# A change to a kernel

A Trainium2 kernel in raw Bass. Each change is traced through the code before it is run; then its result is given, and at the end why.

## The inputs

From the reference program:

~~~python
D_MODEL = 1024
BATCH = 1
SEQ = 512
DEPTH = 1
A_HEADS = 8
A_HEAD_DIM = 64
A_WIDTH = A_HEADS * A_HEAD_DIM
Q_LORA_RANK = 256
IDX_HEADS = 4
IDX_DIM = 64
TOPK_MAX = 256
Q_BLOCK = 128
B_WIDTH = 512
B_EXPAND = 128
B_HEADS = B_WIDTH // B_EXPAND
B_HEAD_V = B_WIDTH // B_HEADS
CHUNK = 16
D_FF = 4 * D_MODEL
EPS = 1e-6
COL_SIZES = (Q_LORA_RANK, A_WIDTH, A_WIDTH, IDX_DIM, IDX_HEADS,
             B_WIDTH, B_WIDTH, B_WIDTH, B_WIDTH, D_MODEL, D_MODEL)
D_IN = sum(COL_SIZES)
kernel_name = 'hybrid_dsa_hgrn2_gated_block'
_drawn_inputs = setup_inputs
def setup_inputs(seed: int = 0) -> dict:
    key = jax.random.key(seed)
    ks = jax.random.split(key, 24)
    f32 = jnp.float32
    def nrm(k, shape, fan_in):
        return jax.random.normal(k, shape, f32) * (fan_in ** -0.5)
    def gain(k, shape):
        return 1.0 + 0.05 * jax.random.normal(k, shape, f32)
    def bias(k, shape, s=0.01):
        return s * jax.random.normal(k, shape, f32)
    return {
        'x': jax.random.normal(ks[0], (BATCH, SEQ, D_MODEL), f32),
        'c': jax.random.normal(ks[1], (BATCH, D_MODEL), f32),
        'w_ada': nrm(ks[2], (DEPTH, D_MODEL, 6 * D_MODEL), D_MODEL),
        'b_ada': bias(ks[3], (DEPTH, 6 * D_MODEL), 0.02),
        'norm1_g': gain(ks[4], (DEPTH, D_MODEL)),
        'w_in': nrm(ks[5], (DEPTH, D_MODEL, D_IN), D_MODEL),
        'q_lat_norm_g': gain(ks[6], (DEPTH, Q_LORA_RANK)),
        'w_uq': nrm(ks[7], (DEPTH, Q_LORA_RANK, A_WIDTH), Q_LORA_RANK),
        'w_uq_idx': nrm(ks[8], (DEPTH, Q_LORA_RANK, IDX_HEADS * IDX_DIM), Q_LORA_RANK),
        'q_norm_g': gain(ks[9], (DEPTH, A_HEAD_DIM)),
        'k_norm_g': gain(ks[10], (DEPTH, A_HEAD_DIM)),
        'k_idx_norm_g': gain(ks[11], (DEPTH, IDX_DIM)),
        'hgrn_lb': 0.5 * jax.random.normal(ks[12], (DEPTH + 1, B_WIDTH), f32),
        'hgrn_o_norm_g': gain(ks[13], (DEPTH, B_WIDTH)),
        'w_proj_a': nrm(ks[14], (DEPTH, A_WIDTH, D_MODEL), A_WIDTH),
        'w_proj_b': nrm(ks[15], (DEPTH, B_WIDTH, D_MODEL), B_WIDTH),
        'w_out': nrm(ks[16], (DEPTH, D_MODEL, D_MODEL), D_MODEL),
        'norm2_g': gain(ks[17], (DEPTH, D_MODEL)),
        'w_mlp1': nrm(ks[18], (DEPTH, D_MODEL, D_FF), D_MODEL),
        'b_mlp1': bias(ks[19], (DEPTH, D_FF)),
        'w_mlp2': nrm(ks[20], (DEPTH, D_FF, D_MODEL), D_FF),
        'b_mlp2': bias(ks[21], (DEPTH, D_MODEL)),
    }
def setup_inputs(seed=0):
    import zlib
    import numpy as np
    out = dict(_drawn_inputs(seed))
    spreads = {}
    factors = {'norm1_g': 3.087,
     'q_lat_norm_g': 7.025,
     'q_norm_g': 8.0,
     'k_norm_g': 8.0,
     'k_idx_norm_g': 7.707,
     'hgrn_lb': 5.504,
     'hgrn_o_norm_g': 4.594,
     'b_mlp1': 25.038,
     'b_mlp2': 199.248,
     'norm2_g': 4.742}
    for name, (base, spread) in spreads.items():
        noise = np.random.default_rng([zlib.crc32(name.encode()), seed]).standard_normal(out[name].shape)
        drawn = base * np.exp(spread * noise) if base else spread * noise
        out[name] = __import__('jax').numpy.asarray(drawn.astype(out[name].dtype))
    for name, factor in factors.items():
        out[name] = (out[name] * factor).astype(out[name].dtype)
    return out
~~~

## The kernel

This version passes the check below. Parts that the changes do not touch are left out, as marked.

~~~python
from contextlib import ExitStack
import concourse.bass as bass
from concourse import mybir
F32 = mybir.dt.float32
F32R = mybir.dt.float32r
I8 = mybir.dt.int8
ALU = mybir.AluOpType
ACT = mybir.ActivationFunctionType
AXES = mybir.AxisListType
P = 128
WS = 4
EPS = 1e-6
# ... lines 13 to 16 left out
KC, TB, RC, AC, BH, IH, MH = 8, 4, 2, 4, 4, 4, 16
T, D, R, AW, HD, BW = 512, 1024, 256, 512, 64, 512
# ... lines 19 to 22 left out
assert (KC * P, TB * P, RC * P, AC * P, BH * P, 2 * HD, TOPK) == (D, T, R, AW, BW, P, P)
V_G1, V_G2, V_QG = 8, 16, 24
V_B1 = 26
V_B2 = V_B1 + 2 * MH
# ... lines 27 to 32 left out
N_COL = V_KIG + 8
# ... lines 34 to 37 left out
U_1 = [U_O + KC, U_O + KC + 2 * MH]
U_2 = [u + MH for u in U_1]
N_UNITS = U_2[1] + MH
def hybrid_block(nc, xt, c, cols, ada_t, w_units, out):
    groups = [0] * U_UQ + [4] + [1] * (N_UNITS - U_B)
    for n in U_2:
        groups[n:n + MH] = [0] * MH
# ... lines 45 to 48 left out
    E_1 = [E_O + KC, E_O + 2 * KC + MH]
    E_2 = [e + MH for e in E_1]
# ... lines 51 to 53 left out
    with ExitStack() as ctx:
# ... lines 55 to 72 left out
        u_hi = place("u_hi", RB, [P, MH, T], F32R)
# ... lines 74 to 84 left out
        u_lo = place("u_lo", RA, [P, MH, T], F32R)
        RL = 168 * KB
        XR = 207 * KB
        kw = place("kw", RL, [P, T])
        lat_hi = place("lat_hi", RL + 4 * KB, [P, RC, T], F32R)
        lat_lo = place("lat_lo", RL + 8 * KB, [P, RC, T], F32R)
        kiT = place("kiT", RL + 12 * KB, [P, T])
        qiT = place("qiT", RL + 16 * KB, [P, RC, T])
        sq = place("sq", RL + 20 * KB, [P, 2, T])
# ... lines 94 to 125 left out
        def tile_forms(name, homes):
            return [[(x, place(f"{name}_hi{i}_{x}", o, [P, w, HF], F32R),
                      place(f"{name}_lo{i}_{x}", o + KB * w, [P, w, HF], F32R),
                      place(f"{name}_raw{i}_{x}", o + KB * w, [P, w, HF])) for x, o, w in home]
                    for i, home in enumerate(homes)]
        whole = lambda o: [(0, o, 3)]
        tx = [tile_forms("tx", [whole(o * KB) for o in (182, 188, 194, 207, 160, 176, 213)]
                         + [[(0, 219 * KB, 1), (1, 166 * KB, 1), (2, 200 * KB, 1)]]),
              tile_forms("ty", [whole(o * KB) for o in (176, 182, 188, 194, 160, 207, 213, 64)])]
        t1_raw = place("t1_raw", RA, [P, MH, T])
        wf_home = [24 * KB, 16 * KB, 72 * KB]
        wf_hi = [place(f"wf_hi{i}", o, [P, 7, 2 * P], F32R) for i, o in enumerate(wf_home)]
        wf_home = [40 * KB, 32 * KB, 80 * KB]
        wf_lo = [place(f"wf_lo{i}", o, [P, 7, 2 * P], F32R) for i, o in enumerate(wf_home)]
        wf_raw = [place(f"wf_raw{i}", o, [P, 7, 2 * P]) for i, o in enumerate(wf_home)]
        wf_a = place("wf_a", RA + 38 * KB, [P, 2, 2 * P])
        wf_b = place("wf_b", XR + 12 * KB, [P, 2, 2 * P])
        wf_s = place("wf_s", RL + 4 * KB, [P, 4, 2 * P])
        part = place("part", RL, [P, 2, 2, HF])
        part_n = [place("part_n0", 200 * KB + 3072 + 480, [P, HF]), place("part_n1", RL + 4 * KB, [P, HF])]
        RC_ = 200 * KB
        ident = place("ident", RC_, [P, P])
        ones = place("ones", RC_ + 512, [P, P])
        twins = place("twins", RC_ + 1024, [P, P])
        causal = place("causal", RC_ + 1536, [P, P])
        col = place("col", RC_ + 2048, [P, N_COL])
        mod = place("mod", RC_ + 3072, [P, 6 * KC])
        sc = place("sc", RC_ + 3072 + 192, [P, 64])
        wi_nat = place("wi_nat", RC_ + 3072 + 448, [P, TB, IH])
        top8 = place("top8", RC_ + 3072 + 512, [P, 3, 8])
        smx = place("smx", RC_ + 3072 + 608, [P, 3, AH, TB])
        lvl_mask = place("lvl_mask", RC_ + 3072 + 992, [P, 7, P], I8)
        A1, LBC, OML, XRS, LRS, KRS, LEPS = (sc[:, 0:8], sc[:, 8:12], sc[:, 12:16], sc[:, 16:20], sc[:, 20:24],
                                             sc[:, 24:28], sc[:, 28:32])
        GQK = sc[:, 32:33]
        EPSC = sc[:, 33:34]
        LBD = sc[:, 34:38]
        A2 = sc[:, 40:48]
        ORS = sc[:, 56:60]
        GB2 = sc[:, 48:56]
        KIG = col[0:HD, V_KIG:V_KIG + 1]
        SHIFT1, SCALE1, GATE1, SHIFT2, SCALE2, GATE2 = (mod[:, 8 * i:8 * i + 8] for i in range(6))
        bank = [ctx.enter_context(nc.psum_tensor(f"bank{i}", [P, T], F32)) for i in range(8)]
        def sem(name):
            return ctx.enter_context(nc.semaphore(name))
        c_loaded, col_loaded = sem("c_loaded"), sem("col_loaded")
        c_spread, cs_ready, cact_ready = sem("c_spread"), sem("cs_ready"), sem("cact_ready")
        x_loaded = [sem(f"x_loaded{i}") for i in range(KC // 2)]
        ada_loaded = [sem(f"ada_loaded{i}") for i in range(NR)]
        ada_used = sem("ada_used")
        ada2_loaded, ada2_used = [sem("ada2_loaded_even"), sem("ada2_loaded_odd")], sem("ada2_used")
        w_loaded = [sem(f"w_loaded{i}") for i in range(WS)]
        hi_ready, lo_ready = sem("hi_ready"), sem("lo_ready")
        ones_ready, consts_ready, consts_step = sem("ones_ready"), sem("consts_ready"), sem("consts_step")
        dve_own, act_own = sem("dve_own"), sem("act_own")
        lb_ready, gqk_ready = sem("lb_ready"), sem("gqk_ready")
        xsq_ready, xsq_added, xsq_summed, xroot_ready, xspread = (
            sem("xsq_ready"), sem("xsq_added"), sem("xsq_summed"), sem("xroot_ready"), sem("xspread"))
# ... lines 184 to 189 stand in the diff
        lat_summed, lat_root = sem("lat_summed"), sem("lat_root")
        qi_done, qi_taken, v_unit, v_ready = sem("qi_done"), sem("qi_taken"), sem("v_unit"), sem("v_ready")
        qsq_ready, qsq_summed, q_rooted, q_ready = (sem("qsq_ready"), sem("qsq_summed"), sem("q_rooted"),
                                                    sem("q_ready"))
        sq_ready, sq_summed, rt_ready, rt_used = (sem("sq_ready"), sem("sq_summed"), sem("rt_ready"),
                                                  sem("rt_used"))
        mod_ready = sem("mod_ready")
        t_ready, t_hi, t_lo = sem("t_ready"), sem("t_hi"), sem("t_lo")
        group_done, lin_evac = sem("group_done"), sem("lin_evac")
        wi_turned, wi_ready = sem("wi_turned"), sem("wi_ready")
        score_done, rel_ready, rel_used = sem("score_done"), sem("rel_ready"), sem("rel_used")
        i_done = sem("i_done")
        hg_sig, f_ready, k_ready, e_ready, silu_ready = (sem("hg_sig"), sem("f_ready"), sem("k_ready"),
                                                         sem("e_ready"), sem("silu_ready"))
        lvl_ready, lvl_done, lvl_taken = sem("lvl_ready"), sem("lvl_done"), sem("lvl_taken")
        ks_ready, ks_turned, kn_ready, kv_done, s_ready, o_done = (
            sem("ks_ready"), sem("ks_turned"), sem("kn_ready"), sem("kv_done"), sem("s_ready"),
            sem("o_done"))
        on_ready, o_turned = sem("on_ready"), sem("o_turned")
        osq_ready, osq_summed, ort_ready, o_ready, obhi_ready, ob_ready = (
            sem("osq_ready"), sem("osq_summed"), sem("ort_ready"), sem("o_ready"), sem("obhi_ready"),
            sem("ob_ready"))
        logit_done, logit_masked, exp_done, prob_ready = (
            sem("logit_done"), sem("logit_masked"), sem("exp_done"), sem("prob_ready"))
        prob_turned, probT_ready, pv_done, oahi_ready, oa_ready = (
            sem("prob_turned"), sem("probT_ready"), sem("pv_done"), sem("oahi_ready"), sem("oa_ready"))
        sqo_ready, sqo_added, orow_summed, orow_ready, orow_spread = (
            sem("sqo_ready"), sem("sqo_added"), sem("orow_summed"), sem("orow_ready"), sem("orow_spread"))
        proj_taken = sem("proj_taken")
        out_half, half_evac = sem("out_half"), sem("half_evac")
        sigb_ready = sem("sigb_ready")
        sum_ready, mh_ready, merged_ready = sem("sum_ready"), sem("mh_ready"), sem("merged_ready")
        u_hi_ready = sem("u_hi_ready")
        tform_ready, tform_hi, pair_ready = sem("tform_ready"), sem("tform_hi"), sem("pair_ready")
        gb_ready, bias_ready = sem("gb_ready"), sem("bias_ready")
        wsum_ready, wform_ready, wform_hi = sem("wsum_ready"), sem("wform_ready"), sem("wform_hi")
        quad_done, bank_done, p1_ready = sem("quad_done"), sem("bank_done"), sem("p1_ready")
        out_written, tail_written = sem("out_written"), sem("tail_written")
        assert G[U_1[0]] % 2 == 0 and G[U_1[1]] % 2 == 0
        block = ctx.enter_context(nc.Block())
        ds = bass.ds
        OFF_Q = [P * b * (b + 1) // 2 for b in range(TB)]
        OFF_K = [0, 512, 896, 1152]
        PAIRS = AH // 2
        SCORE_BANK = [7, 0, 1, 2]
        V_BANK = 3
        Q_BANK = [0, 1, 7, 2]
        ADA_PAIR = [0, 0, 3, 6, 8]
        U_F = U_B + 2 * BH
        def hg_slot(which, h):
            return {"k": 0, "q": 1, "e": 4, "f": 5}[which] + 2 * (h % 2)
        def hg(which, h):
            return hg_x[:, hg_slot(which, h)]
        def hg_halves(which, h, H):
            return bass.AP(tensor=hg_x, offset=hg_slot(which, h) * T,
                           ap=[[8 * T, P], [2 * H, T // (2 * H)], [T + H, 2], [1, H]])
        def hg_ends(h, H):
            return bass.AP(tensor=hg_x, offset=hg_slot("f", h) * T + 2 * H - 1,
# ... lines 248 to 411 left out
                for i, m in enumerate((M_H, M_H + 1)):
                    pool.wait_ge(sqo_ready, M_H + 3 * x + i + 1)
                    pool.wait_ge(sqo_added, M_H - 1 + 2 * x + i)
                    nc.gpsimd.tensor_tensor(sq_acc[:, t], sq_acc[:, t], sq_o[:, m % 2, t],
                                            ALU.add).then_inc(sqo_added, 1)
        @block.scalar
        def _(act):
            own = [0]
            def step(ins):
                own[0] += 1
                ins.then_inc(act_own, 1)
                act.wait_ge(act_own, own[0])
            act.dma_start(c_row[0:1, :], c).then_inc(c_loaded, 16)
            act.dma_start(col[:], cols).then_inc(col_loaded, 16)
            def split_hi(n, s=None, width=8):
                if s is None:
                    s = n % WS
                    act.wait_ge(w_loaded[s], 16 * (n // WS + 1))
                nc.scalar.activation(w_hi[:, s, 0:width], w_raw[:, s, 0:width], ACT.Copy).then_inc(hi_ready, 1)
            def x_square(k):
                act.wait_ge(x_loaded[k // 2], 16)
                nc.scalar.activation(x_sq[:, k], xT[:, k], ACT.Square).then_inc(xsq_ready, 1)
            def c_sigmoid(j):
                act.wait_ge(c_spread, j + 1)
                nc.scalar.activation(c_sig[:, j * T:(j + 1) * T], bank[j][:], ACT.Sigmoid).then_inc(cs_ready, 1)
            act.wait_ge(ones_ready, 1)
            nc.scalar.activation(warm[:, 0:2], ident[:, 0:2], ACT.Sigmoid)
            x_square(0)
            x_square(1)
            c_sigmoid(0)
            x_square(2)
            x_square(3)
            c_sigmoid(1)
            x_square(4)
            x_square(6)
            x_square(7)
            nc.scalar.activation(warm[:, 2:4], ident[:, 2:4], ACT.Sqrt)
            act.wait_ge(xsq_summed, KC // 2)
            nc.scalar.activation(XRS, bank[7][:, 0:T:P], ACT.Sqrt, scale=1.0 / D, bias=EPSC
                                 ).then_inc(xroot_ready, 1)
            split_hi(0, width=NA)
            for k in range(KC):
                act.wait_ge(xn_ready, k + 1)
                act.wait_ge(a1_ready, k + 1)
                nc.scalar.activation(h_hi[:, k], tmp[:, k % 2], ACT.Identity, scale=A1[:, k:k + 1],
                                     bias=SHIFT1[:, k:k + 1]).then_inc(t_hi, 1)
                if k >= 2:
                    act.wait_ge(t_lo, k - 1)
                nc.scalar.activation(h_full[:, k % 2], tmp[:, k % 2], ACT.Identity, scale=A1[:, k:k + 1],
                                     bias=SHIFT1[:, k:k + 1]).then_inc(hfull_ready, 1)
                if k + 1 < KC:
                    if k + 1 >= WS:
                        act.wait_ge(slice_done, k + 1 - WS + 1)
                    split_hi(k + 1, width=NA)
            act.wait_ge(slice_done, 5)
            split_hi(U_UQI, width=4)
            act.wait_ge(slice_done, 6)
            split_hi(U_V)
# ... lines 470 to 481 stand in the diff
                act.wait_ge(a_done, 4 + j)
                nc.scalar.activation(kT[:, j], bank[V_BANK + j][:], ACT.Copy).then_inc(k_taken, 1)
            act.wait_ge(ki_summed, 1)
            nc.scalar.activation(KRS, bank[2][:, 0:TB], ACT.Sqrt, scale=1.0 / HD, bias=EPSC
                                 ).then_inc(ki_root, 1)
            split_hi(U_V + 2)
            for m in range(2):
                act.wait_ge(qi_done, m + 1)
                nc.scalar.activation(qiT[:, m], bank[SCORE_BANK[m]][:], ACT.Copy).then_inc(qi_taken, 1)
            act.wait_ge(lb_ready, 1)
            act.wait_ge(lat_summed, 1)
            nc.scalar.activation(LRS, bank[1][:, 0:TB], ACT.Sqrt, scale=1.0 / R, bias=EPSC
                                 ).then_inc(lat_root, 1)
            split_hi(U_V + 3)
            nc.scalar.activation(LBC, LBC, ACT.Exp)
            nc.scalar.activation(OML, OML, ACT.Exp).then_inc(lb_ready, 1)
            nsq = [0]
            def square(src, buf=sq):
                s = nsq[0]
                nsq[0] += 1
                if s >= 2:
                    act.wait_ge(sq_summed, s - 1)
                nc.scalar.activation(buf[:, s % 2], src, ACT.Square).then_inc(sq_ready, 1)
            def root(j, s_last, dst, width):
                act.wait_ge(sq_summed, s_last + 1)
                nc.scalar.activation(dst, bank[6 + j % 2][:], ACT.Sqrt, scale=1.0 / width,
                                     bias=EPSC).then_inc(rt_ready, 1)
            def take(g, dst):
                act.wait_ge(group_done, g + 1)
                nc.scalar.activation(q_sq[:, g], bank[Q_BANK[g]][:], ACT.Square).then_inc(qsq_ready, 1)
                nc.scalar.activation(dst, bank[Q_BANK[g]][:], ACT.Copy).then_inc(lin_evac, 1)
            nrel = [0]
            def relus(qb):
                n = (qb + 1) * P
                for h in range(IH):
                    s = nrel[0]
                    nrel[0] += 1
                    act.wait_ge(score_done, s + 1)
                    if s >= 2:
                        act.wait_ge(rel_used, s - 1)
                    nc.scalar.activation(rel[:, s % 2, 0:n], bank[SCORE_BANK[h]][:, 0:n], ACT.Relu,
                                         scale=HD ** -0.5 * IH ** -0.5).then_inc(rel_ready, 1)
            act.wait_ge(v_unit, 1)
            split_hi(U_UQ)
            relus(1)
            relus(2)
            act.wait_ge(v_unit, 2)
            split_hi(U_B)
            relus(3)
            act.wait_ge(v_unit, 3)
            split_hi(U_B + 1)
            act.wait_ge(v_unit, 4)
            for sb in range(TB):
                nc.scalar.activation(v_nat[:, sb], bank[V_BANK + sb][:], ACT.Copy).then_inc(v_ready, 1)
            split_hi(U_B + 2)
            for j in range(AC):
                take(j, qT[:, j])
            split_hi(U_B + 3)
# ... lines 540 to 550 left out
            def hg_keys(h):
                act.wait_ge(f_ready, h + 1)
                nc.scalar.activation(hg("k", h), hg("f", h), ACT.Identity, scale=-1.0,
# ... lines 554 to 581 left out
            def o_square(h):
# ... lines 583 to 585 left out
                nc.scalar.activation(osq[:], bank[5][:], ACT.Square).then_inc(osq_ready, 1)
            def o_root(h):
                act.wait_ge(osq_summed, h + 1)
                nc.scalar.activation(ORS, ORS, ACT.Sqrt, scale=1.0 / P, bias=EPSC).then_inc(ort_ready, 1)
# ... lines 590 to 651 left out
            for p in range(PAIRS + 1):
# ... lines 653 to 658 left out
                if p < PAIRS:
                    for t, qb, e in heads(p):
                        act.wait_ge(logit_masked, 8 * p + t + 1)
                        w = pr[:, e, OFF_Q[qb]:OFF_Q[qb] + (qb + 1) * P]
                        nc.scalar.activation(w, w, ACT.Exp, scale=-1.0, bias=smx[:, 1, 2 * p + e, qb:qb + 1],
# ... lines 664 to 681 left out
            for m in range(M_H):
# ... lines 683 to 685 left out
                nc.scalar.activation(sq_o[:, m % 2], xT[:, m], ACT.Square).then_inc(sqo_ready, 1)
                split_hi(U_O + m + WS)
            def half_square(m, x):
# ... lines 689 to 694 left out
                nc.scalar.activation(sq_o[:, m % 2, t], xT[:, m, t], ACT.Square).then_inc(sqo_ready, 1)
            def half_root(x):
                act.wait_ge(orow_summed, x + 1)
                b = slice(2 * x, 2 * x + 2)
                nc.scalar.activation(ORS[:, b], bank[7][:, b], ACT.Sqrt, scale=1.0 / D,
# ... lines 700 to 712 left out
            half_hi(0, 2)
            half_hi(0, 3)
            half_hi(0, 4)
            half_square(M_H + 1, 1)
            half_hi(0, 5)
            split_hi(U_O + M_H + 1 + WS)
            half_hi(0, 6)
            half_hi(0, 7)
            half_square(M_H + 2, 1)
            split_hi(U_O + M_H + 2 + WS)
            half_root(1)
            for k in range(KC):
                half_hi(1, k)
            def up_relu(h, j):
                act.wait_ge(group_done, G[U_1[h] + j + 1])
                act.wait_ge(t_lo, T_U + MH * h + j - 1)
                if h and j < 2:
                    act.wait_ge(lin_evac, E_1[1])
                nc.scalar.activation(relu_u[:, j % 2], up_bank(h, j)[:], ACT.Relu,
                                     bias=col[:, V_B1 + MH * h + j:V_B1 + MH * h + j + 1]).then_inc(lin_evac, 1)
            def up_square(h, j):
                w = T if j % 2 else HF
                act.wait_ge(lin_evac, E_1[h] + j + 1)
                nc.scalar.activation(u_hi[:, j, 0:w], relu_u[:, j % 2, 0:w], ACT.Square).then_inc(u_hi_ready, 1)
            def tforms_hi(h, i):
                act.wait_ge(tform_ready, 4 * (KC * h + i + 1))
                for _, hi, _, raw in tx[h][i]:
                    nc.scalar.activation(hi[:], raw[:], ACT.Copy)
                nc.scalar.activation(u_hi[:, 2 * i, HF:T], t1_raw[:, 2 * i, HF:T], ACT.Copy).then_inc(tform_hi, 1)
            def blocks_hi(h, n):
                form_slot_free(act, h, n)
                act.wait_ge(*raw_loaded(h, n))
                nc.scalar.activation(wf_hi[n % RING[h]][:, W_12:W_11 + 1], raw_forms(h, n)[:, W_12:W_11 + 1],
                                     ACT.Copy).then_inc(wform_hi, 1)
            def sums_hi(h, n):
                hi = wf_hi[n % RING[h]]
                act.wait_ge(wform_ready, 2 * (NQ * h + n + 1))
                if n == 1:
                    nc.scalar.activation(hi[:, W_S1:W_S2], wf_a[:], ACT.Copy)
                    nc.scalar.activation(hi[:, W_S2:W_S4 + 1], wf_b[:], ACT.Copy).then_inc(wform_hi, 1)
                else:
                    sums = wf_raw[n % RING[h]][:, W_S1:W_S4 + 1] if in_place(h, n) else wf_s[:]
                    nc.scalar.activation(hi[:, W_S1:W_S4 + 1], sums, ACT.Copy).then_inc(wform_hi, 1)
            def first_part(h, q):
                act.wait_ge(bank_done, 3 * (4 * h + q) + 1)
                act.wait_ge(lin_evac, E_2[h] + max(0, 2 * q - 1))
                nc.scalar.activation(part[:, 0, 0], part_bank(h, q, 0)[:, 0:HF], ACT.Copy).then_inc(p1_ready, 1)
            def out_bias(m):
                act.wait_ge(gb_ready, 1)
                nc.scalar.activation(xT[:, m], xT[:, m], ACT.Identity, bias=GB2[:, m:m + 1]).then_inc(bias_ready, 1)
            for h in range(2):
                if h:
                    act.wait_ge(quad_done, NQ - 1)
                    split_hi(U_1[1])
                    split_hi(U_1[1] + 1)
                    first_part(0, KC // 2 - 1)
                    act.wait_ge(quad_done, NQ)
                    split_hi(U_1[1] + 2)
# ... lines 771 to 782 stand in the diff
                sums_hi(h, 0)
                up_relu(h, MH - 2)
                up_square(h, MH - 2)
                if h == 0:
                    out_bias(KC - 2)
                blocks_hi(h, 1)
                sums_hi(h, 1)
                up_relu(h, MH - 1)
                if h:
                    blocks_hi(h, 2)
                up_square(h, MH - 1)
                if h:
                    sums_hi(h, 2)
                    blocks_hi(h, 3)
                    sums_hi(h, 3)
                    tforms_hi(h, KC - 1)
                else:
                    blocks_hi(h, 2)
                    sums_hi(h, 2)
                    tforms_hi(h, KC - 1)
                    out_bias(KC - 1)
                for n in range(4 if h else 3, NQ):
                    if n >= 3 + RING[h] and (n - 3 - RING[h]) % 4 == 0:
                        first_part(h, (n - 3 - RING[h]) // 4)
                    blocks_hi(h, n)
                    sums_hi(h, n)
            first_part(1, KC // 2 - 1)
            act.wait_ge(lin_evac, E_2[1] + KC - 1)
            act.dma_start(out_v[KC - 1][:, T // 2:T], xT[:, KC - 1, T // 2:T]).then_inc(tail_written, 16)
            act.wait_ge(tail_written, 16)
        @block.vector
        def _(dve):
            own = [0]
            def step(ins):
                own[0] += 1
                ins.then_inc(dve_own, 1)
                dve.wait_ge(dve_own, own[0])
            v = nc.vector
            dve.wait_ge(col_loaded, 16)
            step(v.tensor_tensor(LBD, col[:, V_LB:V_LB + BH], col[:, V_LB + BH:V_LB + 2 * BH], ALU.max))
            v.tensor_tensor(LBC, col[:, V_LB:V_LB + BH], LBD, ALU.subtract)
            v.tensor_tensor(OML, col[:, V_LB + BH:V_LB + 2 * BH], LBD, ALU.subtract).then_inc(lb_ready, 1)
            v.tensor_tensor(GQK, col[:, V_HQ:V_HQ + 1], col[:, V_HK:V_HK + 1], ALU.mult).then_inc(gqk_ready, 1)
            def x_add(p):
                dve.wait_ge(xsq_ready, [2, 4, 5, 7][p])
                v.tensor_tensor(x_sq[:, 2 * p], x_sq[:, 2 * p], x_sq[:, 2 * p + 1], ALU.add).then_inc(xsq_added, 1)
            def c_product(j):
                dve.wait_ge(cs_ready, j + 1)
                v.tensor_tensor(c_act[:, j * T:(j + 1) * T], c_sig[:, j * T:(j + 1) * T], bank[j][:],
                                ALU.mult).then_inc(cact_ready, 1)
            x_add(0)
            c_product(0)
            x_add(1)
            c_product(1)
            dve.wait_ge(x_loaded[2], 16)
            step(v.tensor_tensor(x_sq[:, 5], xT[:, 5], xT[:, 5], ALU.mult))
            x_add(2)
            x_add(3)
            dve.wait_ge(cact_ready, 2)
            def ada_dot1(i):
                f = i // 2 + (0 if i % 2 else KC)
                dve.wait_ge(ada_loaded[i % NR], 16 * (i // NR + 1))
                if i >= 2:
                    dve.wait_ge(ada_used, i - 1)
                v.tensor_tensor_reduce(out=ada_drop[:, i % 2], in0=ada_raw[:, i % NR], in1=c_act[:], scale=1.0,
                                       scalar=col[:, V_BADA + f:V_BADA + f + 1], op0=ALU.mult, op1=ALU.add,
                                       accum_out=mod[:, f:f + 1]).then_inc(ada_used, 1)
            def split_part(n, width):
                dve.wait_ge(hi_ready, n + 1)
                v.tensor_tensor(w_lo[:, n % WS, 0:width], w_raw[:, n % WS, 0:width],
                                w_hi[:, n % WS, 0:width].bitcast(F32), ALU.subtract).then_inc(lo_ready, 1)
            def gain1(k):
                dve.wait_ge(ada_used, 2 * k + 2)
                v.scalar_tensor_tensor(out=A1[:, k:k + 1], in0=SCALE1[:, k:k + 1], scalar=1.0,
                                       in1=col[:, V_G1 + k:V_G1 + k + 1], op0=ALU.add, op1=ALU.mult
                                       ).then_inc(a1_ready, 1)
            ada_dot1(0)
            dve.wait_ge(xroot_ready, 1)
            v.reciprocal(XRS, XRS).then_inc(xroot_ready, 1)
            ada_dot1(1)
            dve.wait_ge(xspread, 1)
            for k in range(KC):
                v.tensor_tensor(tmp[:, k % 2], xT[:, k], bank[7][:], ALU.mult).then_inc(xn_ready, 1)
                gain1(k)
                split_part(k, NA)
                if k + 1 < KC:
                    ada_dot1(2 * k + 2)
                dve.wait_ge(hfull_ready, k + 1)
                v.tensor_tensor(h_lo[:, k], h_full[:, k % 2], h_hi[:, k].bitcast(F32), ALU.subtract
                                ).then_inc(t_lo, 1)
                if k + 1 < KC:
                    ada_dot1(2 * k + 3)
# ... lines 875 to 885 stand in the diff
            dve.wait_ge(ki_spread, 1)
            dve.wait_ge(kw_ready, 1)
            for r in (0, HD):
                v.scalar_tensor_tensor(out=kiT[r:r + HD, :], in0=kw[0:HD, :], scalar=KIG, in1=bank[2][0:HD, :],
                                       op0=ALU.mult, op1=ALU.mult).then_inc(ki_ready, 1)
            dve.wait_ge(lat_root, 1)
            v.scalar_tensor_tensor(out=LEPS, in0=LRS, scalar=EPS, in1=LRS, op0=ALU.mult, op1=ALU.mult)
            step(v.reciprocal(LRS, LRS))
            dve.wait_ge(wi_turned, 1)
            v.tensor_tensor(wi_nat[:], bank[1][:, 8:8 + TB * IH].rearrange("p (b h) -> p b h", b=TB),
                            LRS.unsqueeze(2).to_broadcast([P, TB, IH]), ALU.mult).then_inc(wi_ready, 1)
            def split_lo(n):
                dve.wait_ge(hi_ready, n + 1 - (MH if n >= U_2[0] else 0))
                v.tensor_tensor(w_lo[:, n % WS], w_raw[:, n % WS], w_hi[:, n % WS].bitcast(F32),
                                ALU.subtract).then_inc(lo_ready, 1)
            def scaled(x, k):
                s = KC * x + k
                if s >= 2:
                    dve.wait_ge(t_lo, KC + s - 1)
                t = HALF[x]
                v.scalar_tensor_tensor(out=tmp[:, s % 2, 0:T // 2], in0=xT[:, k, t], scalar=A2[:, k:k + 1],
                                       in1=bank[6 - x][:, t], op0=ALU.mult, op1=ALU.mult).then_inc(t_ready, 1)
            def lows(x, k):
                s = KC * x + k
                t = HALF[x]
                dve.wait_ge(t_hi, KC + s + 1)
                v.scalar_tensor_tensor(out=h_lo[:, k, t], in0=tmp[:, s % 2, 0:T // 2], scalar=SHIFT2[:, k:k + 1],
                                       in1=h_hi[:, k, t].bitcast(F32), op0=ALU.add, op1=ALU.subtract
                                       ).then_inc(t_lo, 1)
            def head_norm(j, dst, g, rr):
                dve.wait_ge(rt_ready, j - 6)
                step(v.reciprocal(rr, rr))
                v.scalar_tensor_tensor(out=dst, in0=dst, scalar=g, in1=rr, op0=ALU.mult,
                                       op1=ALU.mult).then_inc(rt_used, 1)
            dve.wait_ge(wi_ready, 1)
            dve.wait_ge(consts_ready, 1)
            s = 0
            for qb in range(1, TB):
                n = (qb + 1) * P
                for h in range(IH):
                    dve.wait_ge(rel_ready, s + 1)
                    w = wi_nat[:, qb, h:h + 1]
                    if h == 0:
                        v.tensor_scalar(score[:, qb, 0:n], rel[:, s % 2, 0:n], w, None,
                                        ALU.mult).then_inc(rel_used, 1)
                    else:
                        dve.wait_ge(rel_used, s)
                        v.scalar_tensor_tensor(out=score[:, qb, 0:n], in0=rel[:, s % 2, 0:n], scalar=w,
                                               in1=score[:, qb, 0:n], op0=ALU.mult,
                                               op1=ALU.add).then_inc(rel_used, 1)
                    s += 1
                dve.wait_ge(rel_used, s)
                diag = score[:, qb, qb * P:n]
                step(v.tensor_tensor(diag, diag, causal[:], ALU.add))
            base_own = own[0]
            assert base_own >= 2
            for i in range(TOPK // 8):
                for r in range(2):
# ... lines 944 to 996 left out
            def head_out(h):
# ... lines 998 to 1000 left out
                v.scalar_tensor_tensor(out=hg_t[:], in0=bank[7][:], scalar=col[:, V_OG + h:V_OG + h + 1],
# ... lines 1002 to 1094 left out
            def ada_add(i):
# ... lines 1096 to 1100 left out
                v.tensor_tensor_reduce(out=ada_drop2[:], in0=src[:], in1=c_act[:], scale=1.0,
                                       scalar=col[:, V_BADA + f:V_BADA + f + 1], op0=ALU.mult, op1=ALU.add,
# ... lines 1103 to 1108 left out
            for p in range(PAIRS + 1):
# ... lines 1110 to 1114 left out
                if p < PAIRS:
# ... lines 1116 to 1120 left out
                    for t, qb, e in heads(p):
# ... lines 1122 to 1124 left out
                        v.tensor_tensor_reduce(
                            out=pr[:, e, OFF_Q[qb]:OFF_Q[qb] + n], in0=bank[LOGIT_BANK[p > 0][t % 4]][:, 0:n],
                            in1=score[:, qb, 0:n], scale=q_root[:, qb, 2 * p + e:2 * p + e + 1], scalar=-TAKEN, op0=ALU.add, op1=ALU.min,
# ... lines 1128 to 1170 left out
            v.scalar_tensor_tensor(out=A2, in0=SCALE2, scalar=1.0, in1=col[:, V_G2:V_G2 + KC],
# ... lines 1172 to 1220 left out
            def up_tile(h, j):
# ... lines 1222 to 1224 left out
                dve.wait_ge(u_hi_ready, MH * h + j + 1)
# ... lines 1226 to 1300 left out
            for h in range(2):
# ... lines 1302 to 1308 left out
                for j in range(MH - 2):
# ... lines 1310 to 1314 left out
                    if j < MH - WS:
# ... lines 1316 to 1318 left out
                    if h == 0 and j == KC - 1:
                        dve.wait_ge(ada2_used, 4 * KC)
                        v.tensor_tensor(GB2, GATE2, col[:, V_B2:V_B2 + KC], ALU.mult).then_inc(gb_ready, 1)
# ... lines 1322 to 1325 left out
                up_tile(h, MH - 2)
                forms_lo(h, 1)
                if h:
                    sums(h, 2)
                    up_tile(h, MH - 1)
# ... lines 1331 to 1335 left out
                else:
                    up_tile(h, MH - 1)
# ... lines 1338 to 1353 left out
        def _(pe):
# ... lines 1355 to 1364 left out
                end.then_inc(group_done, 1)
            def h_rhs(t):
                return lambda k: t[:, k]
            def row_sums(b0, c0, src, kp, first, last):
                for b in range(TB):
                    end = mm(bank[b0][:, c0 + b:c0 + b + 1], src[0:kp, b * P:(b + 1) * P], ones[0:kp, 0:1],
                             start=first and b == 0, stop=last and b == TB - 1)
                return end
            def row_spread(b0, r):
                for b in range(TB):
                    end = nc.tensor.transpose(bank[b0][:, b * P:(b + 1) * P], r[:, b:b + 1].to_broadcast([P, P]),
                                              ident[:])
                return end
            def idle_products(count):
                for _ in range(count):
                    mm(bank[6][:, 0:P], ones[:], ident[:], start=True, stop=True)
            pe.wait_ge(ones_ready, 1)
            pe.wait_ge(c_loaded, 16)
            for j in range(2):
                mm(bank[j][:], ones[0:1, :], c_row[0:1, j * T:(j + 1) * T], start=True, stop=True
                   ).then_inc(c_spread, 1)
            for p in range(KC // 2):
                pe.wait_ge(xsq_added, p + 1)
                for b in range(TB):
                    t = slice(b * P, (b + 1) * P)
                    end = mm(bank[7][:, t], x_sq[:, 2 * p, t], ones[:], start=p == 0 and b == 0,
                             stop=p == KC // 2 - 1 and b == TB - 1)
                end.then_inc(xsq_summed, 1)
            idle_products(3)
            pe.wait_ge(xroot_ready, 2)
            row_spread(7, XRS).then_inc(xspread, 1)
            idle_products(5)
            def a_pass(w, k, h, units, first=False, last=False):
                for u in units:
                    end = mm(bank[u][:], w[:, k % WS, u], h[:, k], start=first, stop=last)
                return end
            pe.wait_ge(cact_ready, 2)
            for k in range(KC - 1):
                pe.wait_ge(hi_ready, k + 1)
                pe.wait_ge(t_hi, k + 1)
                a_pass(w_hi, k, h_hi, range(NA), first=k == 0)
                pe.wait_ge(lo_ready, k + 1)
                a_pass(w_lo, k, h_hi, range(NA))
                pe.wait_ge(t_lo, k + 1)
                a_pass(w_hi, k, h_lo, range(NA)).then_inc(slice_done, 1)
            k = KC - 1
            pe.wait_ge(hi_ready, k + 1)
            pe.wait_ge(t_hi, k + 1)
            a_pass(w_hi, k, h_hi, range(NA))
            pe.wait_ge(lo_ready, k + 1)
            pe.wait_ge(t_lo, k + 1)
            for u in range(NA):
                a_pass(w_lo, k, h_hi, (u,))
                a_pass(w_hi, k, h_lo, (u,), last=True).then_inc(a_done, 1)
            pe.wait_ge(kwsq_ready, 1)
            pe.wait_ge(kw_ready, 1)
            row_sums(2, 0, kw_sq, HD, True, True).then_inc(ki_summed, 1)
            pe.wait_ge(lo_ready, U_UQI + 1)
# ... lines 1423 to 1428 stand in the diff
                    end = mm(bank[b][:], w_lo[:, U_UQI % WS, j], lat_hi[:, i], start=False, stop=i == 1)
                end.then_inc(qi_done, 1)
            pe.wait_ge(ki_root, 2)
            row_spread(2, KRS).then_inc(ki_spread, 1)
            pe.wait_ge(latsq_added, 1)
            for b in range(TB):
                end = nc.tensor.transpose(bank[1][:, 8 + b * IH:8 + (b + 1) * IH],
                                          kw[HD:HD + IH, b * P:(b + 1) * P], ident[HD:HD + IH, HD:HD + IH])
            end.then_inc(wi_turned, 1)
            row_sums(1, 0, lat_sq, P, True, True).then_inc(lat_summed, 1)
            ns = [0]
            def sum_square(j, first, last, ones_, buf=sq):
                s = ns[0]
                ns[0] += 1
                pe.wait_ge(sq_ready, s + 1)
                if first and j >= 9:
                    pe.wait_ge(rt_ready, j - 8)
                mm(bank[6 + j % 2][:], ones_[:], buf[:, s % 2], start=first, stop=last
                   ).then_inc(sq_summed, 1)
            def sum_squares(j, n, ones_):
                for i in range(n):
                    sum_square(j, i == 0, i == n - 1, ones_)
            nscore = [0]
            def scores(qb):
                n = (qb + 1) * P
                for h in range(IH):
                    r = HD * (h % 2)
                    s = nscore[0]
                    nscore[0] += 1
                    if s >= IH:
                        pe.wait_ge(rel_ready, s - IH + 1)
                    mm(bank[SCORE_BANK[h]][:, 0:n], qiT[r:r + HD, h // 2, qb * P:(qb + 1) * P], kiT[r:r + HD, 0:n],
                       start=True, stop=True).then_inc(score_done, 1)
            def values_step(k):
                n = U_V + k // 2
                if k % 2 == 0:
                    pe.wait_ge(lo_ready, n + 1)
                if k == 0:
                    pe.wait_ge(k_taken, AC)
                j = slice(4 * (k % 2), 4 * (k % 2) + 4)
                wh, wl = (w[:, n % WS, j].rearrange("p j n -> p (j n)") for w in (w_hi, w_lo))
                for sb in range(TB):
                    t = slice(sb * P, (sb + 1) * P)
                    b = V_BANK + sb
                    mm(bank[b][:], h_hi[:, k, t], wh, start=k == 0, stop=False)
                    mm(bank[b][:], h_lo[:, k, t], wh, start=False, stop=False)
                    end = mm(bank[b][:], h_hi[:, k, t], wl, start=False, stop=k == KC - 1)
                if k % 2:
                    end.then_inc(v_unit, 1)
            values_step(0)
            values_step(1)
            pe.wait_ge(qi_taken, 2)
            pe.wait_ge(ki_ready, 2)
            pe.wait_ge(wi_ready, 1)
            scores(1)
            values_step(2)
            scores(2)
            values_step(3)
# ... lines 1487 to 1491 left out
            for m in range(AC):
                product(U_UQ % WS, Q_BANK[m], h_rhs(lat_hi), h_rhs(lat_lo), [4 * k + m for k in range(RC)])
# ... lines 1494 to 1828 left out
            def quads(h, n, kinds=range(7)):
# ... lines 1830 to 1837 left out
                if q == 0:
                    pe.wait_ge(t_lo, T_U + MH * h + 4 * g + 4)
# ... lines 1840 to 1872 left out
def kernel(**inputs):
# ... lines 1874 to 1899 left out
    for half in range(2):
        units[U_1[half]:U_1[half] + MH] = up[MH * half:MH * half + MH]
        quads = (a["w_mlp2"][0][MH * P * half:MH * P * (half + 1)].reshape(4, 2, 2, P, KC // 2, 2, P)
                 .transpose(4, 0, 5, 2, 3, 1, 6))
        kinds = [quads[:, :, d, f] for d, f in ((0, 1), (1, 1), (0, 0), (1, 0))]
        units[U_2[half]:U_2[half] + MH] = np.stack(kinds, axis=3).reshape(MH, P, D)
    cols = np.zeros((P, N_COL), np.float32)
    for first, name in ((V_G1, "norm1_g"), (V_G2, "norm2_g"), (V_QG, "q_lat_norm_g"), (V_B1, "b_mlp1"),
# ... lines 1908 to 1920 left out
~~~

## The check

Each version is built for the chip and then run in the instruction-level simulator with its race detector on. The run must end, and the outputs must be finite and agree with the reference within bounds. A version can fail by a data race, a semaphore race, a deadlock, NaN or inf, wrong values, a read of memory that it has not written, or a refusal by the build. The simulator fills memory that was never written with NaN and refuses most reads of bytes that still belong to an earlier tile. The race detector takes semaphore waits and drains, with what follows from them, as order. Queue order serves between TensorE's matmuls and transposes, except in the row-tile case below; on another engine it does not order a compute instruction's write after an earlier compute instruction's read, whatever the distance. It also counts as data races, when nothing orders them, two engines on one PSUM bank and 32-partition quadrant, reads included; two matmuls from different row tiles of one tiling mode into one bank and quadrant; and two Pool instructions in which different Q7 cores both read or both write the same 16 partitions, the cores being counted from each operand's start partition. A wait on an engine's compute instruction covers its earlier compute instructions. Most reads of SBUF or PSUM bytes last written under another tensor's name are refused, padding included.

## Change 1, to the kernel above

~~~diff
--- before.py
+++ after.py
@@ -184,6 +184,7 @@
         a1_ready, xn_ready, hfull_ready = sem("a1_ready"), sem("xn_ready"), sem("hfull_ready")
         slice_done, a_done = sem("slice_done"), sem("a_done")
         lat_ready, latsq_ready, latsq_added = sem("lat_ready"), sem("latsq_ready"), sem("latsq_added")
+        lathi_ready = sem("lathi_ready")
         kw_ready, kwsq_ready, k_taken = sem("kw_ready"), sem("kwsq_ready"), sem("k_taken")
         ki_summed, ki_root, ki_spread, ki_ready = (sem("ki_summed"), sem("ki_root"), sem("ki_spread"),
                                                    sem("ki_ready"))
@@ -470,12 +471,14 @@
             for k in range(RC):
                 act.wait_ge(a_done, k + 1)
                 nc.scalar.activation(lat_hi[:, k], bank[k][:], ACT.Identity,
-                                     scale=col[:, V_QG + k:V_QG + k + 1])
-                nc.scalar.activation(sq[:, k], bank[k][:], ACT.Square).then_inc(latsq_ready, 1)
+                                     scale=col[:, V_QG + k:V_QG + k + 1]).then_inc(lathi_ready, 1)
             act.wait_ge(a_done, 3)
             nc.scalar.activation(kw[0:HD + IH, :], bank[2][0:HD + IH, :], ACT.Copy).then_inc(kw_ready, 1)
             act.wait_ge(t_lo, KC)
             nc.scalar.activation(kw_sq[0:HD, :], bank[2][0:HD, :], ACT.Square).then_inc(kwsq_ready, 1)
+            for k in range(RC):
+                act.wait_ge(lat_ready, k + 1)
+                nc.scalar.activation(sq[:, k], bank[k][:], ACT.Square).then_inc(latsq_ready, 1)
             act.wait_ge(slice_done, 7)
             split_hi(U_V + 1)
             for j in range(AC):
@@ -771,12 +774,14 @@
                     split_hi(U_1[1] + 3)
                 for j in range(MH - 2):
                     up_relu(h, j)
+                    if h == 0 and j == 2:
+                        tforms_hi(0, 0)
                     up_square(h, j)
                     if j < MH - WS:
                         split_hi(U_1[h] + WS + j)
                     if h == 0 and j >= KC:
                         out_bias(j - KC)
-                    if j % 2 and j < MH - 3:
+                    if j % 2 and j < MH - 3 and (h or j > 1):
                         tforms_hi(h, j // 2)
                 blocks_hi(h, 0)
                 tforms_hi(h, KC - 2)
@@ -875,11 +880,12 @@
                 else:
                     split_part(U_UQI, 4)
             for k in range(RC):
-                dve.wait_ge(latsq_ready, k + 1)
+                dve.wait_ge(lathi_ready, k + 1)
                 v.scalar_tensor_tensor(out=lat_lo[:, k], in0=bank[k][:], scalar=col[:, V_QG + k:V_QG + k + 1],
                                        in1=lat_hi[:, k].bitcast(F32), op0=ALU.mult, op1=ALU.subtract
                                        ).then_inc(lat_ready, 1)
             dve.wait_ge(t_lo, KC)
+            dve.wait_ge(latsq_ready, RC)
             v.tensor_tensor(lat_sq[:], sq[:, 0], sq[:, 1], ALU.add).then_inc(latsq_added, 1)
             dve.wait_ge(ki_root, 1)
             v.reciprocal(KRS, KRS).then_inc(ki_root, 1)
@@ -1423,6 +1429,8 @@
             pe.wait_ge(lat_ready, RC)
             for m in range(2):
                 b = SCORE_BANK[m]
+                if b < RC:
+                    pe.wait_ge(latsq_ready, b + 1)
                 for i, j in enumerate((m, 2 + m)):
                     mm(bank[b][:], w_hi[:, U_UQI % WS, j], lat_hi[:, i], start=i == 0, stop=False)
                     mm(bank[b][:], w_hi[:, U_UQI % WS, j], lat_lo[:, i], start=False, stop=False)
~~~

### Trace

1. The diff, hunk by hunk.
 - New semaphore `lathi_ready`.
 - ACT: the `lat_hi` copies now increment `lathi_ready`. The two Squares of `bank[0]` and `bank[1]` into `sq` move behind `kw` and `kw_sq`, each behind `lat_ready >= k + 1`.
 - ACT: for h = 0, `tforms_hi(0, 0)` leaves the end of trip j = 1 and runs in trip j = 2, between `up_relu` and `up_square`.
 - DVE: `lat_lo` waits on `lathi_ready`; `lat_sq` gains `latsq_ready >= RC`.
 - PE: before the index-query products into a bank below RC = 2, a wait on `latsq_ready >= b + 1`.

2. The new semaphore. `sem("lathi_ready")` is created once. ACT alone increments it, to 1 and then 2, and DVE alone waits on it in the printed lines. The printed semaphore list is under the 256 on the core, of which some are reserved, so one more should fit. The name is defined before the engine blocks use it.

3. ACT and DVE on banks 0 and 1. Could they read one bank together? The Trainium skill's PSUM page makes even two reads on one bank and quadrant a collision.
 - k = 0: ACT reads bank 0 for `lat_hi`, giving `lathi_ready` = 1; DVE then reads bank 0, giving `lat_ready` = 1.
 - Meanwhile ACT reads bank 1 after `a_done >= 2`, giving `lathi_ready` = 2; DVE then reads bank 1, giving `lat_ready` = 2.
 - The Square of bank 0 follows `lat_ready >= 1`, and the Square of bank 1 follows `lat_ready >= 2`. DVE may be on bank 1 while ACT squares bank 0, which is a different bank. No pair overlaps.

4. Values and operands. `lat_lo` subtracts `lat_hi`, whose write `lathi_ready` covers. Square reads fp32 PSUM and writes SBUF, as before. `sq[:, 0]` and `sq[:, 1]` are both written before DVE's add, closed by `dve.wait_ge(latsq_ready, RC)`, since that semaphore reaches 2 only after the second Square. `lat_sq` therefore keeps its values.

5. PE overwriting the banks. `lat_ready >= RC` used to imply that the Squares had finished; now it does not. `SCORE_BANK[0]` = 7, so m = 0 takes no added wait, and the Squares do not read bank 7. `SCORE_BANK[1]` = 0, so PE waits for `latsq_ready >= 1`, the Square of bank 0. DVE's read of bank 0 lies under `lat_ready >= 2`. The second Square may still be reading bank 1 while PE writes bank 0; those are separate banks.

6. Bank 1 itself. What holds PE's `wi_turned` transposes and `row_sums(1, ...)` behind the second Square? Both follow `pe.wait_ge(latsq_added, 1)`. That increment comes from DVE's add, which waited for `latsq_ready >= 2`. The chain closes without relying on the old meaning of `lat_ready`.

7. Bank 2. ACT's `kw` and `kw_sq` still carry `kw_ready` and `kwsq_ready`. PE waits on both before `row_sums(2, ...)`. While that runs, ACT's Squares are on banks 0 and 1. `KRS` reads bank 2 only after `ki_summed`.

8. Could the new order stop everything? ACT waits for `t_lo >= 8` and then `lat_ready >= 1, 2`. DVE reaches `lat_ready` = 2 needing only its printed earlier work, `lathi_ready` and its own `t_lo`; ACT issues `lathi_ready` before any of the new waits. DVE then stops on `latsq_ready >= 2`, and ACT gets there without anything DVE does later. PE stops on `latsq_ready >= 1` having already given `a_done` and `slice_done`. ACT's next waits, `slice_done >= 7` and `a_done >= 4 + j`, come from PE's finished loop. There is no cycle.

9. Bytes of `sq`: 188 to 192 KB. Its write now comes later on ACT, behind a superset of the earlier waits, so older tenants are at least as well ordered. Could `kw_sq` share bytes with it? Its placement line is left out. In the passing order the Squares came before `kw_sq`, and DVE's read of `sq` was unordered with that write, so sharing would already have raced. The next writer of `sq`, `square()`, runs after ACT waited for `lat_summed`, hence after `latsq_added`; DVE's read is over.

10. The other waits on `lat_ready`, `latsq_ready` or `latsq_added`, if any stand in Pool's omitted lines, cannot be seen. Totals stay 2, 2 and 1. `hi_ready` keeps its order too, because no `split_hi` changes place relative to another.

11. `tforms_hi(0, 0)`, trips by hand.
 - j = 0: no transform forms.
 - j = 1: the condition `h or j > 1` is false, so it is skipped.
 - j = 2: `up_relu(0, 2)`, `tforms_hi(0, 0)`, `up_square(0, 2)`.
 - j = 3: `tforms_hi(0, 1)`; j = 11: `tforms_hi(0, 5)`.
 - h = 1: j = 1 still runs `tforms_hi(1, 0)`, and j = 2 adds nothing.
 Each index runs once and in order, so `tform_hi` keeps its numbering.

12. Does the delay make a cycle? ACT now needs `up_relu(0, 2)` first: PE's third up group and `t_lo >= T_U + 1`, which is tile 0's low part by `MH * h + j - 1`. Tile 0 needs `u_hi_ready >= 1`, given in trip 0. Suppose DVE waits for `tform_hi` >= 1 directly after tile 1; it has then already given the required `t_lo`. The third up group uses one of the four weight slots whose `split_hi` precedes the loop. The matching DVE and PE lines are left out, but no printed line makes that group need the forms.

13. Memory around the moved forms. `u_hi[:, 0, HF:T]` is untouched by `up_square(0, 0)`, which writes `0:w` with w = HF. The forms neither read nor write `relu_u`, on the printed indices. The `tform_hi` increment sits on the last of the four ACT instructions, and a wait on it covers the earlier ones. `u_hi_ready` = 3 still follows the forms; only `lin_evac` of the third relu no longer does. No printed line uses that count to guard `tx` or `u_hi`.

14. Weighing. The riskiest new access is the late Square of bank 0 against PE's index-query product there, closed by `pe.wait_ge(latsq_ready, b + 1)`; bank 1 is closed through `latsq_added`. The delayed forms keep count and order. The remaining doubt is in omitted DVE, Pool and PE lines. The forecast is a pass.

Verdict before the run: it passes the check (chance of passing: 88 in 100).

### Result

The version passed the check. It also gave the right result on a Trainium2 chip.

## Why change 1 passed

A near version failed with a data race:

~~~text
PsumBankConflict: PSUM bank conflict (core 0): PE WRITE(bank0) and the earlier Activation READ(bank0) both use PSUM bank 0, partitions 0-31, and nothing orders them: the earlier instruction is Activation instruction #45 and engine PE is only synchronized with Activation instructions through #44.
Prior Instruction I-864 : ACT Activation wait:S[lat_ready]>=1 out=[dt.float32@sq_77_set:[[1024, 128], [1, 512]]] in=[dt.float32@bank0_set:[[512, 128], [1, 512]], 0, 1, 0] func=ActivationFunctionType.Square  update:S[latsq_ready]++1
[cut]
~~~

From that version to this one:

~~~diff
--- before.py
+++ after.py
@@ -1430,4 +1430,6 @@
             for m in range(2):
                 b = SCORE_BANK[m]
+                if b < RC:
+                    pe.wait_ge(latsq_ready, b + 1)
                 for i, j in enumerate((m, 2 + m)):
                     mm(bank[b][:], w_hi[:, U_UQI % WS, j], lat_hi[:, i], start=i == 0, stop=False)
~~~

The easiest place to break was bank 0. ACT's Square of `bank[0]` now stands behind `act.wait_ge(lat_ready, k + 1)`, while PE overwrites bank 0 with the index-query product for m = 1, since `SCORE_BANK[1]` is 0. Before the change, DVE's `lat_lo` waited on `latsq_ready`, so PE's `pe.wait_ge(lat_ready, RC)` covered both Squares. Now DVE waits on `lathi_ready`, and that cover is gone. `pe.wait_ge(latsq_ready, b + 1)` restores it with `latsq_ready >= 1`.

The near version lacks only those two lines. Its message names the Square waiting for `S[lat_ready]>=1` as Activation instruction #45, with PE synchronized only through #44. #44 is likely the `kw_sq` Square, which `kwsq_ready` covers. The PE write is likely the m = 1 product; the cut message gives no id for it.

Bank 1 is held by another chain: PE's transposes and `row_sums(1, ...)` follow `latsq_added`, whose add waits for `latsq_ready` at RC = 2. Bank 7, for m = 0, is not read by the Squares.

The deciding rule is in the message and in the Trainium skill's PSUM page: two engines on one bank and quadrant must be ordered. That page describes a hardware error and wrong data; no run of the near version on a chip is shown.

The trace in hindsight. Step 5 decided it, with step 6 for bank 1; the near version's message supports step 5. Step 13 is false in "the last of the four ACT instructions": for i = 0 the home is `whole(...)`, one entry, so `tforms_hi(0, 0)` issues two, one `hi` copy and the `u_hi` copy. The increment is still on the last, so its conclusion stands. Steps 9, 10, 12 and 13 leaned on left-out lines: the place of `kw_sq`, Pool's waits, and the DVE and PE sides of the up loop. The pass settles those doubts for the simulator, and the chip gave the right result.

To carry over. When a PSUM read is moved behind a semaphore that used to come after it, recheck every engine that took that semaphore as proof of the read, and find for each bank the wait that now precedes the next write.
